# A change to a kernel

A Trainium2 kernel in Tile. Each change is traced through the code before it is run; then its result is given, and at the end why.

## The inputs

From the reference program:

~~~python
D_MODEL = 1024
BATCH = 1
SEQ = 2048
DEPTH = 1
MIX_WIDTH = D_MODEL
ATTN_HEAD_DIM = 64
ATTN_WIDTH = MIX_WIDTH // 2
ATTN_HEADS = ATTN_WIDTH // ATTN_HEAD_DIM
ATTN_KV_HEADS = ATTN_HEADS // 4
ATTN_KV_WIDTH = ATTN_KV_HEADS * ATTN_HEAD_DIM
WINDOW = 128
ATTN_BLOCK = 128
HGRN_KEY_DIM = 128
HGRN_WIDTH = MIX_WIDTH - ATTN_WIDTH
HGRN_HEADS = HGRN_WIDTH // HGRN_KEY_DIM
HGRN_VAL_DIM = HGRN_WIDTH // HGRN_HEADS
HGRN_KEY_WIDTH = HGRN_HEADS * HGRN_KEY_DIM
CHUNK = 64
IN_SPLITS = (ATTN_WIDTH, ATTN_KV_WIDTH, ATTN_KV_WIDTH, HGRN_KEY_WIDTH, HGRN_KEY_WIDTH, HGRN_WIDTH, HGRN_WIDTH)
IN_COLS = sum(IN_SPLITS)
IN_OFFSETS = tuple(int(s) for s in np.cumsum(IN_SPLITS)[:-1])
D_FF = ((8 * D_MODEL) // 3 + 255) // 256 * 256
CONV_WIDTH = 3
N_MOD = 6
EPS = 1e-6
kernel_name = "hymba_style_swa_sink_hgrn2_convffn_adaln"
_drawn_inputs = setup_inputs
def setup_inputs(seed: int = 0) -> dict:
    key = jax.random.key(seed)
    ks = jax.random.split(key, 18)
    f32 = jnp.float32
    def normal(k, shape, scale):
        return jax.random.normal(k, shape, f32) * scale
    def gain(k, shape):
        return 1.0 + 0.05 * jax.random.normal(k, shape, f32)
    return {
        "x": normal(ks[0], (BATCH, SEQ, D_MODEL), 1.0),
        "c": normal(ks[1], (BATCH, D_MODEL), 1.0),
        "ada_w": normal(ks[2], (DEPTH, D_MODEL, N_MOD * D_MODEL), 0.5 * D_MODEL ** -0.5),
        "ada_b": normal(ks[3], (DEPTH, N_MOD * D_MODEL), 0.02),
        "mix_norm_g": gain(ks[4], (DEPTH, D_MODEL)),
        "w_in": normal(ks[5], (DEPTH, D_MODEL, IN_COLS), D_MODEL ** -0.5),
        "b_in": normal(ks[6], (DEPTH, IN_COLS), 0.02),
        "attn_sinks": normal(ks[7], (DEPTH, ATTN_HEADS), 0.5),
        "attn_out_g": gain(ks[8], (DEPTH, ATTN_WIDTH)),
        "hgrn_lb_logits": normal(ks[9], (DEPTH + 1, HGRN_KEY_WIDTH), 0.5),
        "hgrn_out_g": gain(ks[10], (DEPTH, HGRN_WIDTH)),
        "w_out": normal(ks[11], (DEPTH, MIX_WIDTH, D_MODEL), MIX_WIDTH ** -0.5),
        "ffn_norm_g": gain(ks[12], (DEPTH, D_MODEL)),
        "w_up": normal(ks[13], (DEPTH, D_MODEL, 2 * D_FF), D_MODEL ** -0.5),
        "conv_w": normal(ks[14], (DEPTH, CONV_WIDTH, D_FF), CONV_WIDTH ** -0.5),
        "conv_b": normal(ks[15], (DEPTH, D_FF), 0.02),
        "w_down": normal(ks[16], (DEPTH, D_FF, D_MODEL), D_FF ** -0.5),
        "final_norm_g": gain(ks[17], (D_MODEL,)),
    }
def setup_inputs(seed=0):
    import zlib
    import numpy as np
    out = dict(_drawn_inputs(seed))
    spreads = {}
    factors = {'mix_norm_g': 4.266,
     'b_in': 4.078,
     'attn_sinks': 200.0,
     'attn_out_g': 25.741,
     'hgrn_lb_logits': 8.0,
     'hgrn_out_g': 7.74,
     'ffn_norm_g': 4.108,
     'conv_b': 26.143}
    for name, (base, spread) in spreads.items():
        noise = np.random.default_rng([zlib.crc32(name.encode()), seed]).standard_normal(out[name].shape)
        drawn = base * np.exp(spread * noise) if base else spread * noise
        out[name] = __import__('jax').numpy.asarray(drawn.astype(out[name].dtype))
    for name, factor in factors.items():
        out[name] = (out[name] * factor).astype(out[name].dtype)
    return out
~~~

## The kernel

This version passes the check below. Parts that the changes do not touch are left out, as marked.

~~~python
from contextlib import ExitStack
import concourse.bass as bass
import concourse.tile as tile
from concourse import mybir
from concourse.masks import make_identity
from concourse._compat import with_exitstack
F32 = mybir.dt.float32
F32R = mybir.dt.float32r
I32 = mybir.dt.int32
U32 = mybir.dt.uint32
AF = mybir.ActivationFunctionType
ALU = mybir.AluOpType
# ... lines 13 to 15 left out
P = 128
D = 1024
KT = D // P
T = 2048
NB = T // P
EPS = 1e-6
GT = 512
NG = T // GT
BPG = GT // P
HT = 1024
FF = 2816
NFF = FF // P
NEG = -1.0e30
@with_exitstack
def kernel_body(ctx, tc, x, c, ada_w, ada_b, mix_norm_g, w_in, b_in, attn_sinks, attn_out_g,
                             hgrn_lb_logits, hgrn_out_g, w_out, ffn_norm_g, w_up, conv_w, conv_b, w_down,
                             final_norm_g, out):
    nc = tc.nc
    V, S, G, TE, SY = nc.vector, nc.scalar, nc.gpsimd, nc.tensor, nc.sync
    x_v, out_v = x[0], out[0]
    ada_v = ada_w[0].rearrange("(k p) n -> p k n", p=P)
    win_v = w_in[0].rearrange("(k p) n -> p k n", p=P)
    wout_v = w_out[0].rearrange("(k p) n -> p k n", p=P)
    wup_v = w_up[0].rearrange("(k p) n -> p k n", p=P)
    wdn_v = w_down[0]
# ... lines 41 to 47 stand in the diff
        return psp.tile([P, 512], F32, tag=tag, bufs=BANKS[tag], name=name)
    turn = [0]
# ... lines 50 to 56 stand in the diff
    def w_raw(shape, nm):
        return wp.tile(shape, F32, tag="wraw", name=f"{nm}r")
    ident = const.tile([P, P], F32, name="ident")
    make_identity(nc, ident)
    ones = const.tile([P, 2], F32, name="ones")
    V.memset(ones, 1.0)
    mhalf = const.tile([P, 8], F32, name="mhalf")
    V.memset(mhalf, -0.5)
    cols = const.tile([P, 208], F32, name="cols")
    names = {}
    def load_rows(eng, dst, specs, base):
        r = 0
        for nm, src, n, view in specs:
            d = dst[r:r + n, :]
            if view is not None:
                d = d.rearrange("r (g e) -> r g e", g=2)
            eng.dma_start(out=d, in_=src)
# ... lines 74 to 78 left out
    def col(nm, i=0, n=1):
        o = names[nm] + i
        return cols[:, o:o + n]
    modc = const.tile([P, 48], F32, name="modc")
    abm = const.tile([P, 4, KT], F32, name="abm")
    def mod_piece(raw, t, ps, eng):
        if eng is TE:
            n, rhs = KT, cond
        else:
            eng.tensor_tensor(out=raw, in0=raw, in1=cond.unsqueeze(2).broadcast_to([P, KT, P]), op=ALU.mult)
            for n in (4, 2):
                eng.tensor_tensor(out=raw[:, 0:n, :], in0=raw[:, 0:n, :], in1=raw[:, n:2 * n, :], op=ALU.add)
            rhs = ones
        for k in range(n):
            TE.matmul(ps[:, 0:1], lhsT=raw[:, k, :], rhs=rhs[:, k:k + 1], start=k == 0, stop=k == n - 1)
        V.tensor_tensor(out=modc[:, t:t + 1], in0=ps[:, 0:1], in1=col("ada_b", t), op=ALU.add)
    def mod_ab(slot, gname, shift0, scale0, k0, n):
        ks_ = slice(k0, k0 + n)
        V.scalar_tensor_tensor(out=abm[:, slot, ks_], in0=modc[:, scale0 + k0:scale0 + k0 + n], scalar=1.0,
                               in1=col(gname, k0, n), op0=ALU.add, op1=ALU.mult)
        V.tensor_copy(out=abm[:, slot + 1, ks_], in_=modc[:, shift0 + k0:shift0 + k0 + n])
    def rstd_of(pool, ss, n, width, nm):
        v = pool.tile([P, n], F32, tag="rs_v", bufs=4, name=f"rv_{nm}")
        G.tensor_scalar(out=v, in0=ss, scalar1=1.0 / width, scalar2=EPS, op0=ALU.mult, op1=ALU.add)
        r = pool.tile([P, n], F32, tag="rs_r", bufs=4, name=f"rr_{nm}")
        G.tensor_tensor(out=r, in0=v, in1=mhalf[:, 0:n], op=ALU.pow)
        return r
    def split(src, hi, lo, hi_eng=None, lo_eng=None):
        if hi_eng is V:
            V.tensor_copy(out=hi, in_=src)
        else:
            S.activation(hi, src, AF.Copy)
        (lo_eng or V).tensor_tensor(out=lo, in0=src, in1=hi.bitcast(F32), op=ALU.subtract)
    def norm_rows(pool, xt, nm, tag, bufs):
        ss = pool.tile([P, 2], F32, tag="ss", bufs=4, name=f"ss_{nm}")
        for i in range(2):
            junk = pool.tile([P, 512], F32, tag=tag, bufs=bufs, name=f"junk_{nm}_{i}")
            S.activation(junk, xt[:, i * 512:(i + 1) * 512], AF.Square, accum_out=ss[:, i:i + 1])
        V.tensor_tensor(out=ss[:, 0:1], in0=ss[:, 0:1], in1=ss[:, 1:2], op=ALU.add)
        return rstd_of(pool, ss[:, 0:1], 1, D, nm)
    def modulate_k(pool, xn, slot, k, hhi, hlo, nm, tag, bufs, ps, hi_eng=None):
        for b in range(BPG):
            TE.transpose(ps[:, b * P:(b + 1) * P], xn[b][:, k * P:(k + 1) * P], ident)
        hf = pool.tile([P, GT], F32, tag=tag, bufs=bufs, name=f"hf_{nm}_{k}")
        S.activation(hf, ps, AF.Identity, scale=abm[:, slot, k:k + 1], bias=abm[:, slot + 1, k:k + 1])
        split(hf, hhi[:, k, :], hlo[:, k, :], hi_eng)
    def mm3(ps, lh, ll, rh, rl, first, last):
        TE.matmul(ps, lhsT=lh, rhs=rh, start=first, stop=False)
# ... lines 127 to 132 stand in the diff
        su = setup.enter_context(tc.tile_pool(name="su", bufs=1))
        rA = su.tile([P, P], F32, name="rA")
        rc = su.tile([KT, P], F32, name="rc")
        SY.dma_start(out=rc, in_=rows_of(c[0]))
        nA = load_rows(S, rA, [
            ("ada_b", rows_of(ada_b[0]), 48, None),
            ("mix_g", rows_of(mix_norm_g[0]), 8, None),
            ("b_in", rows_of(b_in[0]), 22, None),
        ], 0)
        psC = bank("rowsC", "tp")
        TE.transpose(psC[:, 0:KT], rc, ident[0:KT, 0:KT])
        cond = const.tile([P, KT], F32, name="cond")
        S.activation(cond, psC[:, 0:KT], AF.Sigmoid)
        V.tensor_tensor(out=cond, in0=psC[:, 0:KT], in1=cond, op=ALU.mult)
        xs = []
        ada0 = {}
        def load_x(b):
            t = mt.tile([P, D], F32, tag="x", bufs=4, name=f"x_{b}")
            SY.dma_start(out=t, in_=x_v[b * P:(b + 1) * P, :])
            return t
        def load_ada0(t):
            ada0[t] = su.tile([P, KT, P], F32, tag="ada0", bufs=8, name=f"ada0_{t}")
            SY.dma_start(out=ada0[t], in_=ada_v[:, :, t * P:(t + 1) * P])
        xs += [load_x(b) for b in range(BPG)]
        load_ada0(KT)
        load_ada0(0)
        psA = bank("rowsA", "tp")
        TE.transpose(psA[:, 0:nA], rA[0:nA, :], ident[0:nA, 0:nA])
        V.tensor_copy(out=cols[:, 0:nA], in_=psA[:, 0:nA])
        def norm_x(t, b):
            r = norm_rows(mt, t, f"x{b}", "ln", 3)
            if b < BPG:
                S.activation(t, t, AF.Copy, scale=r)
            else:
                V.tensor_scalar(out=t, in0=t, scalar1=r, scalar2=None, op0=ALU.mult)
        def new_h(nm):
            return (hp_.tile([P, KT, GT], F32R, tag="hhi", name=f"hhi_{nm}"),
                    hp_.tile([P, KT, GT], F32R, tag="hlo", name=f"hlo_{nm}"))
# ... lines 171 to 176 left out
        def load_wi(pp, nm):
            c0 = 1792 + pp * 256
            ws = []
# ... lines 180 to 186 left out
        def load_wq(pp, nm):
            ws = [w_tiles([P, KT, P], f"{nm}_{jj}") for jj in range(2)]
            for q in range(2):
# ... lines 190 to 194 left out
                for jj in range(2):
                    wh, wl = (t[:, kq, :].rearrange("p k (g e) -> p k g e", g=2) for t in ws[jj])
                    split(r[:, :, :, jj * 64:(jj + 1) * 64], wh, wl)
            return ws
        units = []
        for g in range(NG):
            def add(key, fn, a):
                units.append(((g,) + key, fn, a, f"w{g}_" + "_".join(str(e) for e in key)))
# ... lines 203 to 273 left out
        V.tensor_copy(out=cols[:, nA:nA + nB], in_=psB[:, 0:nB])
        lbt = su.tile([P, 4, 4], F32, name="lbt")
        V.tensor_tensor(out=lbt[:, 0, :], in0=col("lb", 0, 4), in1=col("lb", 4, 4), op=ALU.max)
        V.tensor_tensor(out=lbt[:, 1, :], in0=col("lb", 0, 4), in1=lbt[:, 0, :], op=ALU.subtract)
        V.tensor_tensor(out=lbt[:, 2, :], in0=col("lb", 4, 4), in1=lbt[:, 0, :], op=ALU.subtract)
        S.activation(lbt[:, 1:3, :], lbt[:, 1:3, :], AF.Exp)
        V.tensor_tensor(out=lbt[:, 2, :], in0=lbt[:, 1, :], in1=lbt[:, 2, :], op=ALU.add)
        V.reciprocal(out=lbt[:, 2, :], in_=lbt[:, 2, :])
        lbc = m1.tile([P, 4], F32, name="lbc")
        V.tensor_tensor(out=lbc, in0=lbt[:, 1, :], in1=lbt[:, 2, :], op=ALU.mult)
        omc = m1.tile([P, 4], F32, name="omc")
        V.tensor_scalar(out=omc, in0=lbc, scalar1=-1.0, scalar2=1.0, op0=ALU.mult, op1=ALU.add)
        sink = m1.tile([P, 8], F32, name="sink")
        SY.dma_start(out=sink, in_=attn_sinks[0].partition_broadcast(P))
        nsink = m1.tile([P, 8], F32, name="nsink")
        V.tensor_scalar(out=nsink, in0=sink, scalar1=-1.0, scalar2=None, op0=ALU.mult)
        bi_bc = m1.tile([P, 512], F32, name="bi_bc")
        SY.dma_start(out=bi_bc, in_=b_in[0, 1792:2304].partition_broadcast(P))
        ip = su.tile([P, P], I32, name="ip")
        G.iota(ip, pattern=[[0, P]], base=0, channel_multiplier=1)
        it = su.tile([P, P], I32, name="it")
        G.iota(it, pattern=[[1, P]], base=0, channel_multiplier=0)
        ix = su.tile([P, P], I32, name="ix")
        V.tensor_tensor(out=ix, in0=ip, in1=it, op=ALU.bitwise_xor)
        fx = su.tile([P, P], F32, name="fx")
        V.tensor_copy(out=fx, in_=ix)
        fp = su.tile([P, P], F32, name="fp")
        V.tensor_copy(out=fp, in_=ip)
        ft = su.tile([P, P], F32, name="ft")
        V.tensor_copy(out=ft, in_=it)
        mc_q = m1.tile([P, P], U32, name="mc_q")
        V.tensor_tensor(out=mc_q, in0=ft, in1=fp, op=ALU.is_le)
        mc_s = m1.tile([P, P], F32, name="mc_s")
        V.tensor_tensor(out=mc_s, in0=fp, in1=ft, op=ALU.is_le)
        mp_s = m1.tile([P, P], F32, name="mp_s")
        V.tensor_tensor(out=mp_s, in0=fp, in1=ft, op=ALU.is_gt)
        up_s = su.tile([P, P], F32, name="up_s")
        V.tensor_tensor(out=up_s, in0=ft, in1=fp, op=ALU.is_gt)
        lev = {}
        for h in (1, 2, 4, 8, 16):
            t1 = su.tile([P, P], F32, name=f"lvt{h}")
            V.scalar_tensor_tensor(out=t1, in0=fx, scalar=float(h), in1=up_s, op0=ALU.is_ge, op1=ALU.mult)
            lev[h] = m1.tile([P, P], U32, name=f"lev{h}")
            V.scalar_tensor_tensor(out=lev[h], in0=fx, scalar=float(2 * h), in1=t1, op0=ALU.is_lt, op1=ALU.mult)
        def bc4(m):
            return m.unsqueeze(1).broadcast_to([P, 4, P])
        setup.close()
        mt2 = mx.enter_context(tc.tile_pool(name="mt2", bufs=2, reuse_waits="tile"))
# ... lines 322 to 324 left out
        def mod_end():
            for k in range(KT):
                mod_ab(2, "ffn_g", 24, 32, k, 1)
            gp = bank("gates_t", "tp")
            TE.transpose(gp[0:8, 0:P], modc[:, 16:24], ident)
            TE.transpose(gp[0:8, P:2 * P], modc[:, 40:48], ident)
            grow = m1.tile([8, 2, P], F32, name="grow")
            V.tensor_copy(out=grow, in_=gp[0:8, 0:2 * P].rearrange("p (a b) -> p a b", a=2))
# ... lines 333 to 339 stand in the diff
                    t = defer.pop(0)
                    raw = mt2.tile([P, KT, P], F32, tag="ada", bufs=1, name=f"ada_{t}")
                    SY.dma_start(out=raw, in_=ada_v[:, :, t * P:(t + 1) * P])
                    mod_piece(raw, t, bank(f"mod_ps{t}", "tp"), V)
                    if not defer:
                        mod_end()
            def proj(w, name):
                ps = bank(name, "mm")
                for k in range(KT):
                    mm3(ps, w[0][:, k, :], w[1][:, k, :], hhi[:, k, :], hlo[:, k, :], k == 0, k == KT - 1)
                return ps
            def proj_i():
                i_tok = mt.tile([P, BPG, 512], F32, tag="i_tok", bufs=1, name=f"itok_{g}")
                for pp in range(2):
                    ws = weights(g, "i", pp)
                    for bp in range(2):
                        ps = bank(f"ps_i{g}_{pp}_{bp}", "mm").rearrange("p (a b) -> p a b", a=2)
                        for bb in range(2):
                            b = 2 * bp + bb
                            bs = slice(b * P, (b + 1) * P)
                            for k in range(KT):
                                wh, wl = (t[:, k % 4, :] for t in ws[k // 4])
                                mm3(ps[:, bb, :], hhi[:, k, bs], hlo[:, k, bs], wh, wl, k == 0, k == KT - 1)
                        cs = slice(pp * 256, (pp + 1) * 256)
                        V.tensor_tensor(out=i_tok[:, 2 * bp:2 * bp + 2, cs], in0=ps,
                                        in1=bi_bc[:, cs].unsqueeze(1).broadcast_to([P, 2, 256]), op=ALU.add)
                return i_tok
            def proj_attn():
                ps = proj(weights(g, "k", 0), f"ps_k{g}")
                kT = mt2.tile([P, GT], F32, tag="kT", name=f"kT_{g}")
                S.activation(kT, ps, AF.Identity, bias=col("b_in", 4))
                ps = proj(weights(g, "v", 0), f"ps_v{g}")
                vT = mt.tile([P, GT], F32, tag="vT", bufs=1, name=f"vT_{g}")
                S.activation(vT, ps, AF.Identity, bias=col("b_in", 5))
                ps = bank(f"vtp_{g}", "tp")
                for b in range(BPG):
# ... lines 376 to 379 left out
                for pp in range(2):
                    ws = weights(g, "qp", pp)
# ... lines 382 to 388 left out
            def attention(qT, kT, v_tok):
                st_, cm, osbs = {}, {}, {}
                def scores(u):
                    b, kvg = divmod(u, 2)
                    gb = g * BPG + b
                    bs = slice(b * P, (b + 1) * P)
                    hp = slice(kvg * 64, kvg * 64 + 64)
# ... lines 396 to 411 left out
                    st = mt2.tile([P, 5, 4], F32, tag="st", bufs=4, name=f"st_{nm}")
# ... lines 413 to 424 left out
                def values(u):
                    b, kvg = divmod(u, 2)
                    gb = g * BPG + b
                    hp = slice(kvg * 64, kvg * 64 + 64)
                    hs = slice(kvg * 4, kvg * 4 + 4)
                    nm = f"{gb}_{kvg}"
                    pst = bank(f"pT_{nm}", "at")
                    for j in range(4):
                        TE.transpose(pst[:, j * P:(j + 1) * P], cm[u][:, j, :], ident)
                    pst = pst.rearrange("p (a b) -> p a b", a=4)
                    pc = mt2.tile([P, 4, P], F32, tag="pc", name=f"pc_{nm}")
                    V.tensor_tensor(out=pc, in0=pst, in1=bc4(mc_s), op=ALU.mult)
                    if gb > 0:
                        pp_ = mt2.tile([P, 4, P], F32, tag="pp", name=f"pp_{nm}")
                        V.tensor_tensor(out=pp_, in0=pst, in1=bc4(mp_s), op=ALU.mult)
                        vp = vk_prev[0] if b == 0 else v_tok[:, b - 1, :]
                    ops = bank(f"att_o{nm}", "at")[:, 0:256].rearrange("p (h e) -> p h e", e=64)
                    for j in range(4):
                        TE.matmul(ops[:, j, :], lhsT=pc[:, j, :], rhs=v_tok[:, b, hp], start=True, stop=gb == 0)
                        if gb > 0:
                            TE.matmul(ops[:, j, :], lhsT=pp_[:, j, :], rhs=vp[:, hp], start=False, stop=True)
                    if kvg == 0:
                        osbs[b] = mt2.tile([P, 8, 64], F32, tag="osb", name=f"osb_{gb}")
                    V.tensor_tensor(out=osbs[b][:, hs, :], in0=ops,
                                    in1=st_[u][:, 4, :].unsqueeze(2).broadcast_to([P, 4, 64]), op=ALU.mult)
                def finish(b):
                    gb = g * BPG + b
                    osf = osbs[b].rearrange("p h e -> p (h e)")
                    sqa = mt2.tile([P, 512], F32, tag="sqa", bufs=1, name=f"sqa_{gb}")
                    ss = mt2.tile([P, 1], F32, tag="ss", bufs=4, name=f"ssa_{gb}")
                    S.activation(sqa, osf, AF.Square, accum_out=ss)
                    r = rstd_of(mt2, ss, 1, 512, f"a{gb}")
                    V.tensor_scalar(out=osf, in0=osf, scalar1=r, scalar2=None, op0=ALU.mult)
                    pst = bank(f"att_t{gb}", "at")
                    for k in range(4):
                        TE.transpose(pst[:, k * P:(k + 1) * P], osf[:, k * P:(k + 1) * P], ident)
# ... lines 461 to 468 stand in the diff
                    if u + 1 < n:
                        scores(u + 1)
                    values(u)
                    if u % 2 == 0 and u > 0:
                        finish(u // 2 - 1)
                finish(BPG - 1)
                vk_prev[:] = [v_tok[:, BPG - 1, :], kT[:, GT - P:GT]]
            qs, ks, fs, ats, on, kts, tots = {}, {}, {}, {}, {}, {}, {}
            def gate_mul(pool, ps, bcol, tag, bufs, nm):
                a = pool.tile([P, GT], F32, tag=tag, bufs=bufs, name=f"a_{nm}")
                S.activation(a, ps, AF.Identity, bias=bcol)
                sg = mt.tile([P, GT], F32, tag="sg", bufs=2, name=f"s_{nm}")
                S.activation(sg, ps, AF.Sigmoid, bias=bcol)
                G.tensor_tensor(out=a, in0=a, in1=sg, op=ALU.mult)
                return a
            def hg_q(h, ps):
                qs[h] = gate_mul(mt, ps, col("b_in", 6 + h), "q", 4, f"q{g}_{h}")
            def hg_f(h, ps):
                f = mt.tile([P, GT], F32, tag="f", name=f"f_{g}_{h}")
                S.activation(f, ps, AF.Sigmoid, bias=col("b_in", 10 + h))
                V.tensor_scalar(out=f, in0=f, scalar1=omc[:, h:h + 1], scalar2=lbc[:, h:h + 1], op0=ALU.mult,
                                op1=ALU.add)
                k = mt.tile([P, GT], F32, tag="K", bufs=2, name=f"K_{g}_{h}")
                V.tensor_scalar(out=k, in0=f, scalar1=-1.0, scalar2=1.0, op0=ALU.mult, op1=ALU.add)
                fs[h], ks[h] = f, k
            def hg_scores(hs_):
# ... lines 495 to 497 left out
                def full(h, label):
                    ps = bank(f"lv_{g}_{h}_{label}", "hg")
                    for cc in range(4):
                        cs = slice(cc * P, (cc + 1) * P)
                        TE.matmul(ps[:, cs], lhsT=ks[h][:, cs], rhs=qs[h][:, cs], start=True, stop=True)
# ... lines 503 to 507 left out
                while w <= 64:
                    ns = GT // (2 * w)
                    for h in hs_:
                        q, k, at = qs[h], ks[h], ats[h]
# ... lines 512 to 538 left out
                for h in hs_:
                    pst = bank(f"ktp_{g}_{h}", "hg")
                    for cc in range(4):
                        cs = slice(cc * P, (cc + 1) * P)
                        TE.transpose(pst[:, cs], ks[h][:, cs], ident)
                    kts[h] = mt.tile([P, 4, P], F32, tag="KT", name=f"KT_{g}_{h}")
                    S.activation(kts[h], pst.rearrange("p (a b) -> p a b", a=4), AF.Copy)
            def hg_state(hs_):
                st_in = {}
                for h in hs_:
                    nm = f"{g}_{h}"
                    hc = slice(h * P, (h + 1) * P)
                    ups = bank(f"U_{nm}", "hg").rearrange("p (a b) -> p a b", a=4)
                    for cc in range(4):
                        TE.matmul(ups[:, cc, :], lhsT=kts[h][:, cc, :], rhs=i_tok[:, cc, hc], start=True, stop=True)
# ... lines 554 to 556 left out
                    for cc in range(4):
                        dst = car if cc == 3 else mid[:, cc, :]
                        if st_in[h][cc] is None:
                            V.tensor_copy(out=dst, in_=ups[:, cc, :])
                        else:
                            V.scalar_tensor_tensor(out=dst, in0=st_in[h][cc], scalar=tots[h][:, cc:cc + 1],
                                                   in1=ups[:, cc, :], op0=ALU.mult, op1=ALU.add)
                    scar[h] = car
                for h in hs_:
                    nm = f"{g}_{h}"
                    hc = slice(h * P, (h + 1) * P)
                    ops = bank(f"ho_{nm}", "hg").rearrange("p (a b) -> p a b", a=4)
                    for cc in range(4):
                        cs = slice(cc * P, (cc + 1) * P)
                        s_in = st_in[h][cc]
                        TE.matmul(ops[:, cc, :], lhsT=ats[h][:, cc, :], rhs=i_tok[:, cc, hc], start=True,
                                  stop=s_in is None)
                        if s_in is not None:
                            TE.matmul(ops[:, cc, :], lhsT=qs[h][:, cs], rhs=s_in, start=False, stop=True)
                    on[h] = mt2.tile([P, 4, P], F32, tag="on", bufs=4, name=f"on_{nm}")
                    S.activation(on[h], ops, AF.Square)
                    ss = mt.tile([P, 4], F32, tag="ss4", bufs=4, name=f"ssh_{nm}")
                    V.tensor_reduce(out=ss, in_=on[h], axis=AX.X, op=ALU.add)
                    r = rstd_of(mt, ss, 4, P, f"h{nm}")
                    V.tensor_tensor(out=on[h], in0=ops, in1=r.unsqueeze(2).broadcast_to([P, 4, P]), op=ALU.mult)
            def hg_out(h, ps):
                nm = f"{g}_{h}"
                gt = gate_mul(mt2, ps, col("b_in", 18 + h), "gt", 2, f"g{nm}")
                pst = bank(f"otp_{nm}", "tp")
# ... lines 586 to 592 stand in the diff
                hg_q(0, ps0[0])
                hg_q(1, ps0[1])
                hg_f(0, ps0[2])
                hg_f(1, ps0[3])
            else:
                for h in range(2):
                    proj_h(hg_q, h, "hq")
                    proj_h(hg_f, h, "hf")
            if g + 1 < NG:
                xs = [load_x((g + 1) * BPG + b) for b in range(BPG)]
                for b in range(BPG):
                    norm_x(xs[b], (g + 1) * BPG + b)
            weights(g, "i", 0, ahead=1)
# ... lines 606 to 608 left out
            for h in range(2, 4):
                proj_h(hg_q, h, "hq")
                after()
                proj_h(hg_f, h, "hf")
# ... lines 613 to 619 left out
            weights(g, "hg", 0)
            attention(*qkv)
            for h in range(4):
                proj_h(hg_out, h, "hg")
                after()
            if g + 1 < NG:
                hh = new_h(f"{g + 1}")
# ... lines 627 to 795 stand in the diff
def kernel(**inputs):
    import numpy as _np
    import concourse.bacc as _bacc
    import concourse.tile as _tile
    from concourse import mybir as _mybir
    from concourse.bass_utils import run_bass_kernel_spmd as _run
    nc = _bacc.Bacc("TRN2", target_bir_lowering=False, num_devices=1)
    arrays, args = {}, []
    for name in _INS:
        a = _np.ascontiguousarray(inputs[name])
        arrays[f"in_{name}_dram"] = a
        args.append(nc.dram_tensor(f"in_{name}_dram", a.shape, _mybir.dt.from_np(a.dtype), kind="ExternalInput").ap())
    for i, (shape, dtype) in enumerate(_OUTS):
        dt = _mybir.dt.from_np(_np.dtype(dtype))
        args.append(nc.dram_tensor(f"out_{i}_dram", shape, dt, kind="ExternalOutput").ap())
# ... lines 811 to 813 left out
    got = tuple(r.results[0][f"out_{i}_dram"] for i in range(len(_OUTS)))
    return got[0]
~~~

## The check

Each version is built for the chip and then run in the instruction-level simulator with its race detector on. The run must end, and the outputs must be finite and agree with the reference within bounds. A version can fail by a data race, a semaphore race, a deadlock, NaN or inf, wrong values, a read of memory that it has not written, or a refusal by the build. The simulator fills memory that was never written with NaN and refuses most reads of bytes that still belong to an earlier tile. Tile gives a tile its slot at its first write; tiles of one tag take their slots in the order in which the code first writes them, while other ready work may be reordered; a deadlock over slots is found when the kernel is built.

## Change 1, to the kernel above

~~~diff
--- before.py
+++ after.py
@@ -41,7 +41,10 @@
     const = ctx.enter_context(tc.tile_pool(name="const", bufs=1))
     dram = ctx.enter_context(tc.tile_pool(name="dram", bufs=1, space=DRAM))
     psp = ctx.enter_context(tc.tile_pool(name="psp", bufs=1, space=PSUM))
-    mix_d = [dram.tile([D, HT], F32, name=f"mix_d{i}") for i in range(T // HT)]
+    mix_d = [dram.tile([P, BPG, KT, P], F32, name=f"mix_d{i}") for i in range(NG)]
+    x1_d = [dram.tile([P, D], F32, name=f"x1_d{i}") for i in range(NB)]
+    h2_d = [dram.tile([P, KT, HT], F32, name=f"h2_d{i}") for i in range(T // HT)]
+    act_d = [[dram.tile([P, HT], F32, name=f"act_d{i}_{ff}") for ff in range(NFF)] for i in range(T // HT)]
     mod_d = dram.tile([16, P], F32, name="mod_d")
     BANKS = {"mm": 3, "hg": 2, "at": 2, "tp": 1}
     def bank(name, tag):
@@ -50,7 +53,6 @@
     def spare(name, tags=("hg", "hg", "at", "at")):
         turn[0] += 1
         return bank(name, tags[turn[0] % len(tags)])
-    hp_ = ctx.enter_context(tc.tile_pool(name="hp", bufs=1))
     wp = ctx.enter_context(tc.tile_pool(name="wp", bufs=3))
     def w_tiles(shape, nm):
         return (wp.tile(shape, F32R, tag="whi", name=f"{nm}h"), wp.tile(shape, F32R, tag="wlo", name=f"{nm}l"))
@@ -127,6 +129,7 @@
         TE.matmul(ps, lhsT=lh, rhs=rl, start=False, stop=False)
         TE.matmul(ps, lhsT=ll, rhs=rh, start=False, stop=last)
     with ExitStack() as mx:
+        hp_ = mx.enter_context(tc.tile_pool(name="hp", bufs=1))
         mt = mx.enter_context(tc.tile_pool(name="mt", bufs=2))
         m1 = mx.enter_context(tc.tile_pool(name="m1", bufs=1))
         setup = ExitStack()
@@ -333,7 +336,6 @@
             for i in range(2):
                 SY.dma_start(out=mod_d[8 * i:8 * i + 8, :], in_=grow[:, i, :])
         for g in range(NG):
-            lb0 = (g % 2) * GT
             hhi, hlo = hh
             def after():
                 if defer:
@@ -461,8 +463,7 @@
                     mo = mt2.tile([P, 4, P], F32, tag="mo", name=f"mo_{gb}")
                     V.tensor_tensor(out=mo, in0=pst.rearrange("p (a b) -> p a b", a=4),
                                     in1=col("ag", 0, 4).unsqueeze(2).broadcast_to([P, 4, P]), op=ALU.mult)
-                    SY.dma_start(out=mix_d[g // 2][0:512, lb0 + b * P:lb0 + (b + 1) * P]
-                                 .rearrange("(k p) t -> p k t", p=P), in_=mo)
+                    SY.dma_start(out=mix_d[g][:, b, 0:4, :], in_=mo)
                 n = 2 * BPG
                 scores(0)
                 for u in range(n):
@@ -586,7 +587,7 @@
                 for cc in range(4):
                     TE.transpose(pst[:, cc * P:(cc + 1) * P], on[h][:, cc, :], ident)
                 V.scalar_tensor_tensor(out=gt, in0=pst, scalar=col("hg", h), in1=gt, op0=ALU.mult, op1=ALU.mult)
-                SY.dma_start(out=mix_d[g // 2][512 + h * P:512 + (h + 1) * P, lb0:lb0 + GT], in_=gt)
+                SY.dma_start(out=mix_d[g][:, :, 4 + h, :], in_=gt.rearrange("p (b t) -> p b t", b=BPG))
             def proj_h(fn, h, nm):
                 fn(h, proj(weights(g, nm, h), f"ps_{nm}{g}_{h}"))
             if g == 0:
@@ -627,169 +628,282 @@
                 for k in range(KT):
                     modulate_k(mt, xs, 0, k, hh[0], hh[1], f"h{g + 1}", "ln", 3, bank(f"tp{g + 1}_{k}", "tp"), V)
         assert not defer
-    f1 = ctx.enter_context(tc.tile_pool(name="f1", bufs=1, reuse_waits="tile"))
-    ft_ = ctx.enter_context(tc.tile_pool(name="ft", bufs=2, reuse_waits="tile"))
+    ta = ctx.enter_context(tc.tile_pool(name="ta", bufs=1, reuse_waits="tile"))
+    tb = ctx.enter_context(tc.tile_pool(name="tb", bufs=1, reuse_waits="tile"))
+    sp = ctx.enter_context(tc.tile_pool(name="sp", bufs=1, reuse_waits="tile"))
+    gp_ = ctx.enter_context(tc.tile_pool(name="gp", bufs=1, reuse_waits="tile"))
+    wk = ctx.enter_context(tc.tile_pool(name="wk", bufs=1, reuse_waits="tile"))
     mod_f = mod_d.rearrange("r e -> (r e)")
-    gate_f = None
-    def chunk_tiles(ch, nm):
-        pool, sfx = (hp_, "") if ch == 0 else (f1, "2")
-        return (pool.tile([P, KT, GT], F32R, tag="hhi" + sfx, name=f"{nm}h"),
-                pool.tile([P, KT, GT], F32R, tag="hlo" + sfx, name=f"{nm}l"))
-    def load_wout(hf_, pc_):
-        cs = slice(pc_ * 256, (pc_ + 1) * 256)
-        ws = []
+    KH = KT // 2
+    ring = ("mm", "hg", "at", "mm", "hg", "at", "mm")
+    def acc(name):
+        turn[0] += 1
+        return bank(name, ring[turn[0] % len(ring)])
+    def w4(name, dt=F32, n=D):
+        return wk.tile([P, n], dt, tag="w4", bufs=6, name=name)
+    def w2(name):
+        return wk.tile([P, GT], F32, tag="w2", bufs=2, name=name)
+    def t_block(i, nm):
+        pool = ta if i < 3 else tb
+        return (pool.tile([P, KH, GT], F32R, tag=f"T{i}h", name=f"{nm}h"),
+                pool.tile([P, KH, GT], F32R, tag=f"T{i}l", name=f"{nm}l"))
+    def s_tile(nm):
+        return sp.tile([P, 2, KH * P], F32, tag="s", name=nm)
+    def flat(t):
+        return t.rearrange("p k t -> p (k t)")
+    def load_gate(i):
+        t = gp_.tile([P, D], F32, tag="gate", name=f"gate{i}")
+        SY.dma_start(out=t, in_=mod_f[i * D:(i + 1) * D].partition_broadcast(P))
+        return t
+    def load_wout(nh, kh):
+        w = t_block(3 + 2 * nh + kh, f"wo{nh}{kh}")
         for q in range(2):
-            nm = f"wo{hf_}_{pc_}_{q}"
-            r = w_raw([P, 4, 256], nm)
-            SY.dma_start(out=r, in_=wout_v[:, 4 * q:4 * q + 4, cs])
-            G.tensor_tensor(out=r, in0=r, in1=gate_m[:, cs].unsqueeze(1).broadcast_to([P, 4, 256]), op=ALU.mult)
-            w = w_tiles([P, 4, 256], nm)
-            split(r, w[0], w[1])
-            ws.append(w)
-        return ws
-    def load_mix(hf_, ch):
-        t = chunk_tiles(ch, f"m{hf_}_{ch}")
-        for k in range(0, KT, 2):
-            m = w_raw([P, 2, GT], f"mr_{hf_}_{ch}_{k}")
-            SY.dma_start(out=m, in_=mix_d[hf_][k * P:(k + 2) * P, ch * GT:(ch + 1) * GT]
-                         .rearrange("(a p) t -> p a t", p=P))
-            split(m, t[0][:, k:k + 2, :], t[1][:, k:k + 2, :], lo_eng=G if k % 4 else V)
-        return t
-    def load_up(hf_, ff):
-        ws = []
+            k0 = kh * KH + 2 * q
+            r = w_raw([P, 2, 512], f"wor{nh}{kh}{q}")
+            SY.dma_start(out=r, in_=wout_v[:, k0:k0 + 2, nh * 512:(nh + 1) * 512])
+            split(r, w[0][:, 2 * q:2 * q + 2, :], w[1][:, 2 * q:2 * q + 2, :], lo_eng=G if q else V)
+        return w
+    def load_mix(b):
+        r = w_raw([P, KT, P], f"mr{b}")
+        SY.dma_start(out=r, in_=mix_d[b // BPG][:, b % BPG, :, :])
+        a = w_tiles([P, KT, P], f"m{b}")
+        split(r, a[0], a[1])
+        xt = w4(f"x1_{b}")
+        SY.dma_start(out=xt, in_=x_v[b * P:(b + 1) * P, :])
+        return a, xt
+    def norm_block(b, xt):
+        r = norm_rows(wk, xt, f"f{b}", "w2", 2)
+        xn = w4(f"xn{b}")
+        V.tensor_scalar(out=xn, in0=xt, scalar1=r, scalar2=None, op0=ALU.mult)
+        hf = w4(f"hf{b}")
+        for i in range(2):
+            ps = bank(f"tpg{b}_{i}", "tp")
+            for kk in range(KH):
+                k = i * KH + kk
+                TE.transpose(ps[:, kk * P:(kk + 1) * P], xn[:, k * P:(k + 1) * P], ident)
+            for kk in range(KH):
+                k = i * KH + kk
+                S.activation(hf[:, k * P:(k + 1) * P], ps[:, kk * P:(kk + 1) * P], AF.Identity,
+                             scale=abm[:, 2, k:k + 1], bias=abm[:, 3, k:k + 1])
+        t0 = (b % 8) * P
+        SY.dma_start(out=h2_d[b // 8][:, :, t0:t0 + P], in_=hf.rearrange("p (k t) -> p k t", k=KT))
+    T_OF = {"B11": 0, "B21": 1, "T2": 2, "T3": 3, "T1": 4, "T4": 5, "B22": 6}
+    tops = {}
+    def new_t(hf_, keys):
+        for key in keys:
+            tops[key] = t_block(T_OF[key], f"t{hf_}_{key}")
+    def build_t(hf_, k, early, late, eng=G, lo_eng=V):
+        rl = w_raw([P, 2, GT], f"tl{hf_}_{k}")
+        SY.dma_start(out=rl, in_=h2_d[hf_][:, k, :].rearrange("p (c t) -> p c t", c=2))
+        rh = w_raw([P, 2, GT], f"th{hf_}_{k}")
+        SY.dma_start(out=rh, in_=h2_d[hf_][:, KH + k, :].rearrange("p (c t) -> p c t", c=2))
+        tt = s_tile(f"tt{hf_}_{k}")
+        def put(key, src):
+            split(src, tops[key][0][:, k, :], tops[key][1][:, k, :], lo_eng=lo_eng)
+        eng.tensor_tensor(out=tt[:, 0, :], in0=rl[:, 1, :], in1=rl[:, 0, :], op=ALU.subtract)
+        eng.tensor_tensor(out=tt[:, 1, :], in0=rh[:, 1, :], in1=tt[:, 0, :], op=ALU.subtract)
+        if early:
+            put("B11", rl[:, 0, :])
+            put("B21", rh[:, 0, :])
+            put("T2", tt[:, 1, :])
+        if late:
+            eng.tensor_tensor(out=rl[:, 1, :], in0=rh[:, 1, :], in1=rl[:, 1, :], op=ALU.subtract)
+            put("T3", rl[:, 1, :])
+            put("T1", tt[:, 0, :])
+            eng.tensor_tensor(out=tt[:, 1, :], in0=rh[:, 0, :], in1=tt[:, 1, :], op=ALU.subtract)
+            put("T4", tt[:, 1, :])
+            put("B22", rh[:, 1, :])
+    halo = gp_.tile([P, NFF, 2], F32, name="halo")
+    V.memset(halo, 0.0)
+    def prep_up(hf_, ff):
+        return prep_up_sums(*prep_up_raw(hf_, ff))
+    def prep_up_raw(hf_, ff):
+        nm = f"{hf_}_{ff}"
+        raw = []
         for which in range(2):
-            nm = f"wu{hf_}_{ff}_{which}"
-            r = w_raw([P, KT, P], nm)
+            r = w_raw([P, KT, P], f"wu{nm}_{which}")
             c0 = which * FF + ff * P
             SY.dma_start(out=r, in_=wup_v[:, :, c0:c0 + P])
-            w = w_tiles([P, KT, P], nm)
-            split(r, w[0], w[1])
-            ws.append(w)
-        return ws
-    def prefetch(hf_):
-        wo = load_wout(hf_, 0)
-        return [load_mix(hf_, 0), load_mix(hf_, 1)], wo
-    gate_m = f1.tile([P, D], F32, name="gate_m")
-    SY.dma_start(out=gate_m, in_=mod_f[0:D].partition_broadcast(P))
-    ahead = prefetch(0)
+            raw.append(r)
+        ru, rv = (flat(r).rearrange("p (a n) -> p a n", a=2) for r in raw)
+        wu = w_tiles([P, KT, P], f"wus{nm}")
+        split(raw[0], wu[0], wu[1])
+        st = s_tile(f"s{nm}")
+        G.tensor_tensor(out=st[:, 0, :], in0=rv[:, 0, :], in1=rv[:, 1, :], op=ALU.add)
+        G.tensor_tensor(out=rv[:, 0, :], in0=ru[:, 0, :], in1=rv[:, 0, :], op=ALU.subtract)
+        G.tensor_tensor(out=st[:, 1, :], in0=st[:, 0, :], in1=ru[:, 0, :], op=ALU.subtract)
+        wv = w_tiles([P, KT, P], f"wvs{nm}")
+        split(raw[1], wv[0], wv[1])
+        return nm, ru, st, wu, wv
+    def prep_up_sums(nm, ru, st, wu, wv):
+        ws = (sp.tile([P, KT, P], F32R, tag="sh", name=f"ws{nm}h"), sp.tile([P, KT, P], F32R, tag="sl", name=f"ws{nm}l"))
+        split(st, flat(ws[0]).rearrange("p (a n) -> p a n", a=2), flat(ws[1]).rearrange("p (a n) -> p a n", a=2))
+        G.tensor_tensor(out=st[:, 1, :], in0=ru[:, 1, :], in1=st[:, 1, :], op=ALU.subtract)
+        w4_ = (sp.tile([P, KH, P], F32R, tag="s4h", name=f"w4{nm}h"), sp.tile([P, KH, P], F32R, tag="s4l", name=f"w4{nm}l"))
+        split(st[:, 1, :], flat(w4_[0]), flat(w4_[1]))
+        def part(w, i):
+            return tuple(t[:, i * KH:(i + 1) * KH, :] for t in w)
+        return {"A11": part(wu, 0), "A12": part(wu, 1), "S3": part(wv, 0), "A22": part(wv, 1), "S1": part(ws, 0),
+                "S2": part(ws, 1), "S4": w4_}
+    PRODUCTS = {1: ("A11", "B11"), 2: ("A12", "B21"), 3: ("S4", "B22"), 4: ("A22", "T4"), 5: ("S1", "T1"),
+                6: ("S2", "T2"), 7: ("S3", "T3")}
+    def up(hf_, ff, ws, order):
+        nm = f"{hf_}_{ff}"
+        ub = w4(f"ub{nm}", n=2 + HT)
+        vv = w4(f"v{nm}").rearrange("p (c t) -> p c t", c=2)
+        u2 = w2(f"u2{nm}")
+        uc = ub[:, 2:2 + HT].rearrange("p (c t) -> p c t", c=2)
+        V.tensor_copy(out=ub[:, 0:2], in_=halo[:, ff, :])
+        def add(dst, ps, other):
+            V.tensor_tensor(out=dst, in0=ps, in1=other, op=ALU.add)
+        done = {}
+        for pr in order:
+            a, b = PRODUCTS[pr]
+            (wh, wl), (th, tl) = ws[a], tops[b]
+            ps = acc(f"ps_u{nm}_{pr}")
+            for k in range(KH):
+                mm3(ps, wh[:, k, :], wl[:, k, :], th[:, k, :], tl[:, k, :], k == 0, k == KH - 1)
+            done[pr] = ps
+            if pr == 1:
+                S.activation(u2, ps, AF.Copy)
+            elif pr == 2:
+                add(uc[:, 0, :], ps, u2)
+            elif pr == 3:
+                add(uc[:, 1, :], ps, u2)
+            elif pr == 4:
+                add(vv[:, 0, :], ps, vv[:, 0, :])
+            elif pr == 5:
+                add(vv[:, 1, :], ps, vv[:, 0, :])
+                add(u2, ps, u2)
+            if pr in (2, 6) and 2 in done and 6 in done:
+                add(u2, done[6], u2)
+            if pr in (2, 6, 7) and 2 in done and 6 in done and 7 in done:
+                add(vv[:, 0, :], done[7], u2)
+        V.tensor_copy(out=halo[:, ff, :], in_=ub[:, HT:HT + 2])
+        cc = w4(f"cc{nm}")
+        S.activation(cc, ub[:, 2:2 + HT], AF.Identity, scale=col("cw", 2 * NFF + ff), bias=col("cb", ff))
+        V.scalar_tensor_tensor(out=cc, in0=ub[:, 1:1 + HT], scalar=col("cw", NFF + ff), in1=cc, op0=ALU.mult,
+                               op1=ALU.add)
+        V.scalar_tensor_tensor(out=cc, in0=ub[:, 0:HT], scalar=col("cw", ff), in1=cc, op0=ALU.mult, op1=ALU.add)
+        S.activation(cc, cc, AF.Silu)
+        V.tensor_tensor(out=cc, in0=cc, in1=vv.rearrange("p c t -> p (c t)"), op=ALU.mult)
+        SY.dma_start(out=act_d[hf_][ff], in_=cc)
+    def prep_down(hf_, ch, ff, acts):
+        nm = f"{hf_}_{ch}_{ff}"
+        r = w_raw([P, D], f"wd{nm}")
+        SY.dma_start(out=r, in_=wdn_v[ff * P:(ff + 1) * P, :])
+        w = w_tiles([P, D], f"wds{nm}")
+        if ff % 2 == 0:
+            ra = w4(f"ar{nm}").rearrange("p (i t) -> p i t", i=2)
+            for i in range(2):
+                SY.dma_start(out=ra[:, i, :], in_=act_d[hf_][ff + i][:, ch * GT:(ch + 1) * GT])
+            ah = w4(f"ah{nm}", F32R).rearrange("p (i t) -> p i t", i=2)
+            al = w4(f"al{nm}", F32R).rearrange("p (i t) -> p i t", i=2)
+            split(ra, ah, al)
+            acts[:] = [ah, al]
+        split(r, w[0], w[1])
+        return w, (acts[0][:, ff % 2, :], acts[1][:, ff % 2, :])
+    def down_mm(ps, unit, b4, first, last):
+        (wh, wl), (ah, al) = unit
+        bs = slice(b4 * P, (b4 + 1) * P)
+        for nh in range(2):
+            ns = slice(nh * 512, (nh + 1) * 512)
+            mm3(ps[b4][nh], ah[:, bs], al[:, bs], wh[:, ns], wl[:, ns], first, last)
+    def finish(hf_, b, ps, x2):
+        for nh in range(2):
+            ns = slice(nh * 512, (nh + 1) * 512)
+            t = w2(f"t{b}_{nh}")
+            V.tensor_tensor(out=t, in0=ps[nh], in1=gate[:, ns], op=ALU.mult)
+            V.tensor_tensor(out=x2[:, ns], in0=t, in1=x2[:, ns], op=ALU.add)
+        r = norm_rows(wk, x2, f"o{b}", "w2", 2)
+        V.scalar_tensor_tensor(out=x2, in0=x2, scalar=r, in1=fin_g, op0=ALU.mult, op1=ALU.mult)
+        SY.dma_start(out=out_v[b * P:(b + 1) * P, :], in_=x2)
+    def load_x2(b):
+        t = sp.tile([P, D], F32, tag=("sh", "sl")[b % 2], name=f"x2_{b}")
+        SY.dma_start(out=t, in_=x1_d[b])
+        return t
+    mixes = [load_mix(0)]
+    gate = load_gate(0)
+    wo = [[load_wout(nh, kh) for kh in range(2)] for nh in range(2)]
+    mixes.append(load_mix(1))
+    fin_g = gp_.tile([P, D], F32, name="fin_g")
+    SY.dma_start(out=fin_g, in_=final_norm_g.partition_broadcast(P))
+    pend = None
+    for b in range(NB):
+        if b + 2 < NB:
+            mixes.append(load_mix(b + 2))
+        (ah, al), xt = mixes[b]
+        for nh in range(2):
+            ps = acc(f"ps_o{b}_{nh}")
+            for k in range(KT):
+                wh, wl = (t[:, k % KH, :] for t in wo[nh][k // KH])
+                mm3(ps, ah[:, k, :], al[:, k, :], wh, wl, k == 0, k == KT - 1)
+            ns = slice(nh * 512, (nh + 1) * 512)
+            t = w2(f"ot{b}_{nh}")
+            V.tensor_tensor(out=t, in0=ps, in1=gate[:, ns], op=ALU.mult)
+            G.tensor_tensor(out=xt[:, ns], in0=t, in1=xt[:, ns], op=ALU.add)
+        SY.dma_start(out=x1_d[b], in_=xt)
+        if pend is not None:
+            norm_block(*pend)
+        pend = (b, xt)
+        if b == 9:
+            new_t(0, ("B11", "B21", "T2"))
+        if 10 <= b < 14:
+            build_t(0, b - 10, True, False)
+    norm_block(*pend)
+    new_t(0, ("T3", "T1", "T4", "B22"))
+    ups = prep_up(0, 0)
+    for k in range(KH):
+        build_t(0, k, False, True)
+    gate = load_gate(1)
+    order0 = (1, 6, 2, 7, 5, 4, 3)
+    order1 = (1, 7, 2, 6, 5, 4, 3)
     for hf_ in range(T // HT):
-        t0 = hf_ * HT
-        x1 = []
-        def load_x1():
-            b = len(x1)
-            t = f1.tile([P, D], F32, tag="x1", bufs=8, name=f"x1_{hf_}_{b}")
-            SY.dma_start(out=t, in_=x_v[t0 + b * P:t0 + (b + 1) * P, :])
-            x1.append(t)
-        def norm_mod(ch):
-            hi, lo = chunk_tiles(ch, f"h2_{hf_}_{ch}")
-            xns = []
-            for b in range(4 * ch, 4 * ch + 4):
-                r = norm_rows(f1, x1[b], f"f{hf_}_{b}", "cc", 3)
-                xn = ft_.tile([P, D], F32, tag="draw", bufs=4, name=f"xn_{hf_}_{b}")
-                V.tensor_scalar(out=xn, in0=x1[b], scalar1=r, scalar2=None, op0=ALU.mult)
-                xns.append(xn)
-            for k in range(KT):
-                modulate_k(f1, xns, 2, k, hi, lo, f"g{hf_}_{ch}", "cc", 3, spare(f"tpg{hf_}_{ch}_{k}"), V)
-            return hi, lo
-        mx_, wo = ahead
-        for b in range(8):
-            load_x1()
-        h2 = []
-        for pc_ in range(4):
-            cs = slice(pc_ * 256, (pc_ + 1) * 256)
-            ws = wo
-            for bp in range(4):
-                ps = bank(f"ps_o{hf_}_{pc_}_{bp}", "mm").rearrange("p (a b) -> p a b", a=2)
-                for bb in range(2):
-                    b = 2 * bp + bb
-                    bs = slice((b % 4) * P, (b % 4 + 1) * P)
-                    ah, al = mx_[b // 4]
-                    for k in range(KT):
-                        wh, wl = (t[:, k % 4, :] for t in ws[k // 4])
-                        mm3(ps[:, bb, :], ah[:, k, bs], al[:, k, bs], wh, wl, k == 0, k == KT - 1)
-                for bb in range(2):
-                    b = 2 * bp + bb
-                    V.tensor_tensor(out=x1[b][:, cs], in0=ps[:, bb, :], in1=x1[b][:, cs], op=ALU.add)
-                if bp == 0 and pc_ < 3:
-                    wo = load_wout(hf_, pc_ + 1)
-                if pc_ == 3 and bp == 0:
-                    wu = load_up(hf_, 0)
-                if pc_ == 3 and bp % 2 == 1:
-                    h2.append(norm_mod(bp // 2))
-        if gate_f is None:
-            gate_f = f1.tile([P, D], F32, name="gate_f")
-            SY.dma_start(out=gate_f, in_=mod_f[D:2 * D].partition_broadcast(P))
-            halo = f1.tile([P, NFF, 2], F32, name="halo")
-            V.memset(halo, 0.0)
-        acts = {}
-        def up(ff):
-            acts[ff] = []
-            ws = wu if ff == 0 else load_up(hf_, ff)
-            for ch in range(2):
-                nm = f"{hf_}_{ff}_{ch}"
-                pss = []
-                for which in range(2):
-                    ps = bank(f"ps_uv{nm}_{which}", "mm")
-                    wh, wl = ws[which]
-                    for k in range(KT):
-                        mm3(ps, wh[:, k, :], wl[:, k, :], h2[ch][0][:, k, :], h2[ch][1][:, k, :], k == 0, k == KT - 1)
-                    pss.append(ps)
-                pu, pv = pss
-                ub = ft_.tile([P, 2 + GT], F32, tag="ub", name=f"ub_{nm}")
-                V.tensor_copy(out=ub[:, 0:2], in_=halo[:, ff, :])
-                S.activation(ub[:, 2:2 + GT], pu, AF.Copy)
-                V.tensor_copy(out=halo[:, ff, :], in_=ub[:, GT:GT + 2])
-                cc = f1.tile([P, GT], F32, tag="cc", bufs=3, name=f"cc_{nm}")
-                S.activation(cc, pu, AF.Identity, scale=col("cw", 2 * NFF + ff), bias=col("cb", ff))
-                V.scalar_tensor_tensor(out=cc, in0=ub[:, 1:1 + GT], scalar=col("cw", NFF + ff), in1=cc,
-                                       op0=ALU.mult, op1=ALU.add)
-                V.scalar_tensor_tensor(out=cc, in0=ub[:, 0:GT], scalar=col("cw", ff), in1=cc,
-                                       op0=ALU.mult, op1=ALU.add)
-                S.activation(cc, cc, AF.Silu)
-                V.tensor_tensor(out=cc, in0=cc, in1=pv, op=ALU.mult)
-                ah = ft_.tile([P, GT], F32R, tag="ah", bufs=5, name=f"ah_{nm}")
-                al = ft_.tile([P, GT], F32R, tag="al", bufs=5, name=f"al_{nm}")
-                split(cc, ah, al)
-                acts[ff].append((ah, al))
-        def down(p):
-            ws = {}
-            for i in range(2):
-                ff = 2 * p + i
-                nm = f"{hf_}_{ff}"
-                r = ft_.tile([P, D], F32, tag="draw", bufs=4, name=f"wd_{nm}")
-                SY.dma_start(out=r, in_=wdn_v[ff * P:(ff + 1) * P, :])
-                G.tensor_tensor(out=r, in0=r, in1=gate_f, op=ALU.mult)
-                for nh in range(2):
-                    dh = ft_.tile([P, 512], F32R, tag="dh", bufs=4, name=f"dh_{nm}_{nh}")
-                    dl = ft_.tile([P, 512], F32R, tag="dl", bufs=4, name=f"dl_{nm}_{nh}")
-                    split(r[:, nh * 512:(nh + 1) * 512], dh, dl)
-                    ws[i, nh] = (dh, dl)
-            for ch in range(2):
-                for b4 in range(4):
-                    b = 4 * ch + b4
-                    bs = slice(b4 * P, (b4 + 1) * P)
-                    for nh in range(2):
-                        ps = spare(f"ps_d{hf_}_{p}_{nh}_{b}")
-                        for i in range(2):
-                            ah, al = acts[2 * p + i][ch]
-                            dh, dl = ws[i, nh]
-                            mm3(ps, ah[:, bs], al[:, bs], dh, dl, i == 0, i == 1)
-                        ns = slice(nh * 512, (nh + 1) * 512)
-                        V.tensor_tensor(out=x1[b][:, ns], in0=ps, in1=x1[b][:, ns], op=ALU.add)
-        for p in range(NFF // 2):
-            up(2 * p)
-            if p > 0:
-                down(p - 1)
-            up(2 * p + 1)
-        if hf_ + 1 < T // HT:
-            ahead = prefetch(hf_ + 1)
-        down(NFF // 2 - 1)
-        fin_g = ft_.tile([P, D], F32, tag="draw", bufs=4, name=f"fin_g{hf_}")
-        SY.dma_start(out=fin_g, in_=final_norm_g.partition_broadcast(P))
-        for b in range(8):
-            r = norm_rows(f1, x1[b], f"o{hf_}_{b}", "cc", 3)
-            V.scalar_tensor_tensor(out=x1[b], in0=x1[b], scalar=r, in1=fin_g, op0=ALU.mult, op1=ALU.mult)
-            SY.dma_start(out=out_v[t0 + b * P:t0 + (b + 1) * P, :], in_=x1[b])
+        for ff in range(NFF):
+            cur = ups
+            if ff + 1 < NFF:
+                ups = prep_up(hf_, ff + 1)
+            else:
+                acts = []
+                units = [prep_down(hf_, 0, f, acts) for f in range(2)]
+            up(hf_, ff, cur, order0 if ff == 0 and hf_ == 0 else order1)
+        todo = [(ch, ff) for ch in range(2) for ff in range(NFF)]
+        nxt = 2
+        for ch in range(2):
+            ps = []
+            for b4 in range(BPG):
+                ps.append([acc(f"ps_d{hf_}{ch}{b4}{nh}") if b4 * 2 + nh < 7 else bank(f"ps_d{hf_}{ch}{b4}{nh}", "tp")
+                           for nh in range(2)])
+            tail = 2
+            for ff in range(NFF):
+                if ff < NFF - tail:
+                    for b4 in range(BPG):
+                        down_mm(ps, units[ff], b4, ff == 0, False)
+                if nxt < len(todo):
+                    c_, f_ = todo[nxt]
+                    if f_ == 0:
+                        acts, units_n = [], []
+                    u = prep_down(hf_, c_, f_, acts)
+                    (units if c_ == ch else units_n).append(u)
+                    nxt += 1
+                elif hf_ == 0 and ff == NFF - 1:
+                    ups = prep_up_raw(1, 0)
+                if hf_ == 0 and ch == 1 and ff in (2, 6, 10, 14):
+                    if ff == 2:
+                        new_t(1, tuple(T_OF))
+                    build_t(1, (ff - 2) // 4, True, True)
+            b0 = hf_ * 8 + ch * BPG
+            x2s = [load_x2(b0), load_x2(b0 + 1)]
+            for b4 in range(BPG):
+                for ff in range(NFF - tail, NFF):
+                    down_mm(ps, units[ff], b4, False, ff == NFF - 1)
+                finish(hf_, b0 + b4, ps[b4], x2s[b4])
+                if b4 + 2 < BPG:
+                    x2s.append(load_x2(b0 + b4 + 2))
+            if ch == 0:
+                units = units_n
+            elif hf_ == 0:
+                ups = prep_up_sums(*ups)
 _INS = ['x', 'c', 'ada_w', 'ada_b', 'mix_norm_g', 'w_in', 'b_in', 'attn_sinks', 'attn_out_g', 'hgrn_lb_logits',
         'hgrn_out_g', 'w_out', 'ffn_norm_g', 'w_up', 'conv_w', 'conv_b', 'w_down', 'final_norm_g']
 _OUTS = [((1, T, D), 'float32')]
~~~

### Trace

1. The hunks in order.
   - DRAM tiles: `mix_d` becomes four `[P, BPG, KT, P]`; `x1_d`, `h2_d` and `act_d` are new.
   - `hp_` moves from `ctx` into `mx`.
   - `lb0` goes; the two `mix_d` stores get new indices.
   - The whole phase after `mx` is replaced: pools `ta`, `tb`, `sp`, `gp_`, `wk`; a 7-entry bank ring `acc`; out-projection per 128-row block; `norm_block`; a seven-product up-projection over `tops`; `prep_down`/`down_mm` with eight open accumulators; `finish`.

2. Layout of `mix_d`. Attention writes `mix_d[g][:, b, 0:4, :]` from `mo` `[P,4,P]`. The old row k*128+p becomes (p,k). The HGRN store writes `[:, :, 4 + h, :]` from `gt` viewed p,b,t; the old row 512+h*128+p is k=4+h. `load_mix(b)` reads `mix_d[b // BPG][:, b % BPG, :, :]`. For b=0, 7 and 15 that is group 0, 1, 3 and sub-block 0, 3, 3. All eight k are written before the read, and Tile's access tracking orders it.

3. Does SBUF hold the new pools? Visible bytes per partition, small tiles rounded to 32:
   - const 1760
   - `wp` 9×4096=36864
   - `ta` 6×8192=49152
   - `tb` 8×8192=65536
   - `sp` 3×4096+2×2048=16384
   - `gp_` 4096+192+4096=8384
   - `wk` 6×4128+2×2048+3×128=29248

   The sum is 207328. The Trainium skill's SBUF page gives about 208 KiB usable, so about 5,500 bytes remain. In the mixing phase `hp_` keeps its size and only changes place. It fits, with a narrow margin.

4. Is the seven-product scheme algebraically right? With A rows u,v and B columns chunk 0,1: `st[:,0]`=A21+A22=S1. `rv[:,0]`=A11−A21=S3, written into raw[1], so `wv` holds S3 and A22. `st[:,1]`=S1−A11=S2. Later `ru[:,1]`−S2 gives S4, after `ws` was split from `st`. On the other side `tt0`=B12−B11=T1, `tt1`=B22−T1=T2, `rl[:,1]`=B22−B12=T3, and `rh[:,0]`−T2=B21−T2, the negated T4.

   Order1 trip: 1 sets u2=P1; 2 sets uc0=P1+P2; 6 sets u2=P1+P6 and then vv0=u2+P7; 5 sets vv1=P5+vv0 and u2+=P5; 4 adds the negated P4 to vv0; 3 sets uc1=P3+u2. These are C11, C22, C21 and C12 of the Winograd form. In order0, product 6 comes before 2: at 2 uc0 takes P1 first, then u2 takes P6, and at 7 vv0 is formed. Each update happens once in both orders.

5. Halo and convolution. Token t is `ub[:, 2+t]`; `ub[:, HT:HT+2]` holds tokens 1022 and 1023. The half-1 read of `halo[:, ff]` follows the half-0 write. `V.memset(halo, 0.0)` covers half 0. Taps read offsets 2, 1, 0 with weights 2, 1, 0. Columns 0 and 1 of `ub` are copied before any tap, and uc0 and uc1 fill the rest.

6. Do the `w4` slots (6) deadlock in the block loop? In iteration b the live tiles are x(b−1), x(b), x(b+1), x(b+2), xn(b−1), hf(b−1): exactly 6. x(b+2) is written first; by then only three x tiles and the previous xn and hf can be held, so one slot is free or becomes free. xn(b−1) reads x(b−1), and needs a slot other than that one; slots come from a free pool, and the previous xn's slot frees after its transposes. For b=1: x0..x3, xn0, hf0. For b=15: no new load, less pressure. No wait depends on later work of its own tag.

7. Up phase, slots. `prep_up(ff+1)` precedes `up(ff)` in the code, while `sh`, `sl`, `s4h`, `s4l` have one slot. Its `ws` write waits for P5 and P6 of `up(ff)`. Does `up(ff)` need anything behind it? It takes `w4`, `w2` and banks, none of which `prep_up` uses, and its own weights were written a trip earlier. `whi` holds wus, wvs and the next wus; the next wvs waits for the current wus. As other ready work may be reordered, the blocked writes step aside. `w4` needs ub, vv, cc, three of six.

8. Changeover at ff=21. `prep_down` for units 0 and 1 reads `act_d[hf_][0]` and `[1]`, already stored. It takes ar, ah, al of `w4`, leaving three for ub, vv, cc, and ar frees after its split. wds0 takes the third `whi`; wds1 waits for `up(21)`, which needs no newer `whi`. This does not cycle.

9. Down phase, banks. Seven consecutive `acc` calls cover the ring: three `mm`, two `hg`, two `at`, whatever `turn` is; the eighth takes `tp`. All eight banks stay open for 22 trips. Does anything inside the loop ask for a bank? `prep_down`, `build_t`, `prep_up_raw` and `finish` do not. Each accumulator has its own bank, so the zero-region clearing that the Trainium skill's PSUM page describes for a first matmul cannot touch another group. `start` is set only at ff=0, `stop` only at ff=21.

10. Down phase, other tags. At ff=k unit k is used, then k+2 is prepared: three `whi`. At ff=20 and 21 of ch 0, units 20 and 21 stay for the tail, unit (1,0) takes the third slot and (1,1) waits for unit 20; the tail needs only `w2`, `sh`, `sl` and the small `ss`, `rs_v`, `rs_r`. `nxt` runs 2..23 in ch 0, so `units_n` has two entries; in ch 1 it runs 24..43. `w4` holds at most two old and three new tiles. In the last trip of half 0, `prep_up_raw(1, 0)` leaves `sh` and `sl` alone; `prep_up_sums` comes after the x2 loads of those tags.

11. `new_t(1, ...)` at ch=1, ff=2 waits for half 0's up matmuls, all earlier. `h2_d[1]` is complete after `norm_block(15)`. `h2_d[0]` is complete when b=8 runs `norm_block(7)`, before `build_t` at b=10. T3..T6 over the `wo` slots wait for block 15's matmuls.

12. Operands. VectorE adds take one PSUM input; GpSimd reads only SBUF; GpSimd's gate sum takes `t` from SBUF. `gate` is replaced by row D:2D only after block 15. The gates now scale the product's columns instead of the weights, which is equal. Matmul outputs are 512 columns, one bank.

13. No fault was found. The riskiest new access is the single-slot `ws` write ahead of `up(ff)`; `T_OF`-held operands and already written weights let `up(ff)` finish and free it. The remaining doubts are the narrow space margin, omitted lines and rounding of the seven-product form; hi/lo splitting keeps the latter small. A pass is forecast.

Verdict before the run: it passes the check (chance of passing: 79 in 100).

### Result

The version passed the check.

## Why change 1 passed

A near version deadlocked:

~~~text
DeadlockException: Deadlock detected!
Tile x2_4_14668 (needed by I-14669, InstDMACopy from kernel.py::823) is waiting for a slot of tag 'sh' of pool 'sp' (bufs=1); all of that tag's slots are held by ws1_0h_14659.
Tile x2_5_14670 (needed by I-14671, InstDMACopy from kernel.py::823) is waiting for a slot of tag 'sl' of pool 'sp' (bufs=1); all of that tag's slots are held by ws1_0l_14660.
Tile wvs1_1h_14808 (needed by I-14810, InstActivation from kernel.py::112) is waiting for a slot of tag 'whi' of pool 'wp' (bufs=3); all of that tag's slots are held by wus1_0h_14647, wus1_1h_14800, wvs1_0h_14655.
[cut]
~~~

From that version to this one (the hunks that bear on the fault; 3 others are left out):

~~~diff
--- before.py
+++ after.py
@@ -717,4 +717,6 @@
     V.memset(halo, 0.0)
     def prep_up(hf_, ff):
+        return prep_up_sums(*prep_up_raw(hf_, ff))
+    def prep_up_raw(hf_, ff):
         nm = f"{hf_}_{ff}"
         raw = []
@@ -733,4 +735,6 @@
         wv = w_tiles([P, KT, P], f"wvs{nm}")
         split(raw[1], wv[0], wv[1])
+        return nm, ru, st, wu, wv
+    def prep_up_sums(nm, ru, st, wu, wv):
         ws = (sp.tile([P, KT, P], F32R, tag="sh", name=f"ws{nm}h"), sp.tile([P, KT, P], F32R, tag="sl", name=f"ws{nm}l"))
         split(st, flat(ws[0]).rearrange("p (a n) -> p a n", a=2), flat(ws[1]).rearrange("p (a n) -> p a n", a=2))
@@ -888,5 +888,5 @@
                     nxt += 1
                 elif hf_ == 0 and ff == NFF - 1:
-                    ups = prep_up(1, 0)
+                    ups = prep_up_raw(1, 0)
                 if hf_ == 0 and ch == 1 and ff in (2, 6, 10, 14):
                     if ff == 2:
@@ -903,4 +903,6 @@
             if ch == 0:
                 units = units_n
+            elif hf_ == 0:
+                ups = prep_up_sums(*ups)
 _INS = ['x', 'c', 'ada_w', 'ada_b', 'mix_norm_g', 'w_in', 'b_in', 'attn_sinks', 'attn_out_g', 'hgrn_lb_logits',
         'hgrn_out_g', 'w_out', 'ffn_norm_g', 'w_up', 'conv_w', 'conv_b', 'w_down', 'final_norm_g']
~~~

The version could most easily have broken where the weights of half 1 are prepared inside the last down trip of half 0. `ws` and the `x2` tiles share the one-slot tags "sh" and "sl": `tag=("sh", "sl")[b % 2]`.

In the near version `ups = prep_up(1, 0)` there wrote `ws1_0h` and `ws1_0l` before `load_x2(b0)` and `load_x2(b0 + 1)`. Their readers are products 5 and 6 of `up(1, 0)`, behind the `finish` calls that need `x2_4` and `x2_5`. The message names exactly these pairs: `x2_4` waits for "sh" held by `ws1_0h`, `x2_5` for "sl" held by `ws1_0l`. `wvs1_1h` waits for "whi", held by `wus1_0h` and `wvs1_0h`, which `up(1, 0)` still has to read, and by `wus1_1h`, which `up(1, 1)` reads; that is likely a consequence. The rest of the message is cut.

Here `prep_up_raw(1, 0)` stops before `ws`, and `ups = prep_up_sums(*ups)` stands after the `b4` loop. So the four x2 loads are written, used and stored first, and `ws` follows. The rule comes from the builder's slot order and the message: tiles of one tag take slots in code order, and a slot frees only after its tile's last use. Three other hunks between the two versions are not printed, so what else they changed is not judged here.

On a chip. No chip run of this version is shown, and a pass in the simulator leaves that open.

The trace in hindsight. Step 10 decided it: "`prep_up_sums` comes after the x2 loads of those tags". That is the line the near version lacked. Step 13 instead named "the single-slot `ws` write ahead of `up(ff)`" as riskiest; the changeover from half 0 to half 1 was the place that broke.

Step 9's "`stop` only at ff=21" holds: the loop passes `False` as `last`, and the tail passes `ff == NFF - 1`; its start claim holds too.

The pass settles the space doubt of step 3 for this build and the rounding doubt of step 13 for the test inputs. Step 3 counted only visible tiles, and steps 7 and 8 relied on the builder letting other ready work pass.

To carry over. Where a prefetch is moved ahead of other code, list every one-slot tag it writes and check that no tile of that tag written later in the code is needed before the prefetched tile's last reader.
